# Transformer layer: windowed sink attention, gated embedding, convolved FFN, two layer norms

A Trainium2 kernel in raw Bass, and a series of changes to it. Each change is traced through the code, then its result is given.

The kernel works through the sequence in `NCH` = 2 chunks of `T` = 1024 rows, each held as `TT` = 8 tiles of 128 rows. In the attention part a call of `pair` overlaps up to three stages on the engines: the query projection of the next head pair, the logits of the current one and the probability-value product of the previous one. Operands of the matmuls, apart from those of the probability-value product, are split into a high part, copied by ACT, and a low part, formed by DVE or GpSimd, and PE accumulates three products of them in PSUM. DVE adds the position bias and takes the row maximum together with the sink, ACT applies the exponential, and GpSimd normalises. Semaphores, some of which start with a credit from `CREDIT`, order the engines against each other, and `own()`, a DVE drain, orders DVE's dependent instructions among themselves.

## The inputs

The reference program's inputs, by name, type and shape:

~~~text
x: float32 [1, 2048, 1024]
p: float32 [1, 1, 2048, 256]
attn_w_qkv: float32 [1, 1024, 1280]
attn_b_qkv: float32 [1, 1280]
attn_sinks: float32 [1, 16]
attn_w_o: float32 [1, 1024, 1024]
mlstm_w_in: float32 [0, 1024, 3088]
mlstm_b_gates: float32 [0, 16]
mlstm_w_out: float32 [0, 1024, 1024]
ln1_g: float32 [1, 1024]
ln1_b: float32 [1, 1024]
ffn_w_up: float32 [1, 1024, 5632]
ffn_conv_w: float32 [1, 3, 5632]
ffn_conv_b: float32 [1, 5632]
ffn_w_down: float32 [1, 2816, 1024]
ple_w: float32 [1, 256, 1024]
ple_gate_w: float32 [1, 1024, 1024]
ple_gate_b: float32 [1, 1024]
ln2_g: float32 [1, 1024]
ln2_b: float32 [1, 1024]
~~~

## The kernel

This version passes the check below. Parts that the changes do not touch are left out, as marked.

~~~python
from contextlib import ExitStack
import concourse.bass as bass
from concourse import mybir
F32 = mybir.dt.float32
F32R = mybir.dt.float32r
ALU = mybir.AluOpType
ACT = mybir.ActivationFunctionType
P = 128
SEQ, D = 2048, 1024
HEADS, KV, HD = 16, 2, 64
FF, PLE = 2816, 256
T = 1024
NCH = SEQ // T
TT = T // P
KT = D // P
HALF = 512
PAIRS = HEADS // KV
NF = FF // P
GROUPS = NF // 2
ALPHA = 2.0 ** 0.25
EPS = 1e-5
MASKED = -1e30
U_K, U_V, U_Q, U_O, U_P, U_G, U_F = 0, 1, 2, 10, 18, 20, 28
UNITS = U_F + 3 * NF
RAW_COUNT = (1 + 10 + (UNITS - 12) // 2, 1 + (UNITS - 12) // 2)
def build(nc, x, p, w_qkv, b_qkv, sinks, w_o, ln1_g, ln1_b, w_up, conv_w, conv_b, w_down,
          ple_w, gate_w, gate_b, ln2_g, ln2_b, out):
    x_v = x.rearrange("b (c t p) d -> (b c) p t d", t=TT, p=P)
    p_v = p.rearrange("l b (c t p) d -> (l b c) p t d", t=TT, p=P)
    out_v = out.rearrange("b (c t p) d -> (b c) t p d", t=TT, p=P)
    wqkv_v = w_qkv.rearrange("l (k p) n -> (l p) k n", p=P)
    wo_v = w_o.rearrange("l (two k p) n -> l two p k n", two=KV, p=HD)
    wup_v = w_up.rearrange("l (k p) n -> (l p) k n", p=P)
    wdn_v = w_down.rearrange("l (f p) n -> (l p) f n", p=P)
    wg_v = gate_w.rearrange("l (k p) n -> (l p) k n", p=P)
    wp_v = ple_w.rearrange("l (k p) n -> (l p) k n", p=P)
    with ExitStack() as ctx:
        base = 16512
        ctx.enter_context(nc.sbuf_tensor("arena", [P, (nc.sbuf_usable_end - base) // 4 - 16], F32))
        taken = [base]
        def at(name, shape, dt, offset):
            return nc.alloc_sbuf_tensor_at(name, shape, dt, offset=offset)
        def room(nbytes):
            o = taken[0]
            taken[0] += (nbytes + 31) // 32 * 32
            assert taken[0] <= nc.sbuf_usable_end
            return o
        def small(name, shape, dt=F32):
            n = 4
            for s in shape[1:]:
                n *= s
            return at(name, shape, dt, room(n))
# ... lines 53 to 87 left out
        stride = 4 * (T + P)
        kT = [at(f"kT{i}", [P, T + P], F32R, kv0 + stride * i) for i in range(2)]
        v = at("v", [P, TT + 1, P], F32, kv0 + stride * 2)
        bias = at("bias", [P, 2, 2, 2 * P], F32, kv0 + stride * 3 + 4 * P)
        wplace = [(w01, w01 + 4096), (w01 + 8192, w01 + 12288),
                  (kv0 + 4 * P, kv0 + stride + 4 * P), (kv0 + 2 * stride + 4 * P, kv0 + 3 * stride + 4 * P)]
        wst = [[at(f"w{s}{'hl'[i]}", [P, 1024], F32R, wplace[s][i]) for i in range(2)] for s in range(4)]
        ident = small("ident", [P, P])
        cw = small("cw", [P, NF, 2, 4])
        cwt = small("cwt", [P, 2, 4])
        h_tail = small("h_tail", [P, NF, 2, 2])
        cols = small("cols", [P, 26])
        bq8 = small("bq8", [P, PAIRS])
        slopes = small("slopes", [P, PAIRS, 2])
        sink_b = small("sink_b", [P, 2, PAIRS])
        nslope = small("nslope", [P, 2])
        nsink_b = small("nsink_b", [P, 2, PAIRS])
        psink = small("psink", [P, 2])
        pnsink = small("pnsink", [P, 2])
        first = small("first", [P, 1])
        negm = small("negm", [P, TT, 2])
        den = small("den", [P, TT, 2])
        smx = small("smx", [P, TT, 2])
        esink = small("esink", [P, TT, 2])
        rden = small("rden", [P, TT, 2])
        stats = small("stats", [P, 2, 2, 6])
        mv = small("mv", [P, TT, 2])
        rstd = small("rstd", [P, TT, 1])
        mhalf = small("mhalf", [P, 1])
        nmr = small("nmr", [P, TT, 1])
        ps = [ctx.enter_context(nc.psum_tensor(f"ps{i}", [P, HALF], F32)) for i in range(8)]
        def sem(name):
            return ctx.enter_context(nc.semaphore(name))
# ... lines 121 to 148 left out
        CREDIT = {"w_lo": 1, "up_ps": 3, "q_sum": 2, "q_lo": 2, "qk_done": 5, "logits_ok": 1,
                  "pv_done": 2, "o_lo": 2, "act_lo": 1, "h_ok": 4, "conv_done": 1, "down_ps": 1,
                  "down_acc": 4, "stored": 1}
        CR = CREDIT
        def raw_of(u):
            return 0 if u == 0 or 2 <= u <= 11 else (1 if u == 1 else (u + 1) % 2)
        def raw_turn(u):
            if u < 2:
                return 0
            if u <= 11:
                return u - 1
            return 11 + (u - 13) // 2 if raw_of(u) == 0 else 1 + (u - 12) // 2
# ... lines 161 to 169 left out
        def split(slot):
            return wst[slot]
        def as_k(w):
            return w[:, :].rearrange("p (k m) -> p k m", k=KT)
        def as_2(w):
            return w[:, :].rearrange("p (k n) -> p k n", k=2)
        def wait_apart(eng, s, value):
            eng.wait_ge(s, value)
            eng.sem_inc(waited, 1)
        def f32(ap):
            return ap.bitcast(F32)
        block = ctx.enter_context(nc.Block())
        @block.sync
        def _(sp):
# ... lines 184 to 189 left out
            def queries(j, w_lo_least):
                wait_apart(sp, w_lo, w_lo_least)
                d = as_k(raw[0])
                for h in range(2):
                    sp.dma_start(d[:, :, h * HD:(h + 1) * HD],
                                 wqkv_v[:, :, bass.ds((j + h * PAIRS) * HD, HD)]).then_inc(raw_in[0], 16)
            def moving_rows(u, wv, k, h, w_lo_least):
                r = raw_of(u)
# ... lines 198 to 214 left out
            with sp.Fori(0, NCH) as c:
# ... lines 216 to 225 left out
                out_rows(1, n0 + U_O + 1)
                wait_apart(sp, q_lo, 2 * PAIRS * (c + 1) + CR["q_lo"])
                out_rows(2, n0 + U_V + 1)
                out_rows(3, n0 + U_O + 2)
                wait_apart(sp, q_ps, 2 * PAIRS * (c + 1))
                sp.dma_start(p_in[:, :, :], p_v[c, :, :, :]).then_inc(p_in_ok, 16)
                wait_apart(sp, pv_done, 8 * PAIRS * (c + 1) + CR["pv_done"])
                sp.dma_start(y[:, :, :], x_v[c, :, :, :]).then_inc(y_in, 16)
                out_rows(4, n0 + U_O + 3)
# ... lines 235 to 264 left out
        def _(pe):
# ... lines 266 to 269 left out
            def mm3(o, a, b, start, stop):
                pe.matmul(o, a[0], b[0], start=start, stop=False, skip_group_check=True)
                pe.matmul(o, a[0], b[1], start=False, stop=False, skip_group_check=True)
                return pe.matmul(o, a[1], b[0], start=False, stop=stop, skip_group_check=True)
# ... lines 274 to 308 left out
            def v_turn(c):
                for h in range(2):
                    pe.wait_ge(v_sum, c * 2 + h + 1)
                    for i in range(4):
                        last = pe.transpose(ps[6 + h][:, i * P:(i + 1) * P],
                                            v_tmp[:, (4 * h + i) * P:(4 * h + i + 1) * P], ident[:, :])
                    last.then_inc(v_turned, 1)
            def pair(c, j, par, q, qk, pv, other=None):
                J = c * PAIRS + j
                w = split((par + 1) % 2)
                for b in range(TT):
                    half, slot = b // 4, b % 2
                    if pv:
                        pe.wait_ge(prob_ok, (J - 1) * 8 + b + 1)
                        if b >= 2:
                            pe.wait_ge(probT_ok[slot], (J - 1) * 4 + b // 2)
                        for kt in range(2):
                            for h in range(2):
                                last = pe.transpose(ps[4 + slot][:, (2 * kt + h) * P:(2 * kt + h + 1) * P],
                                                    logit[:, b, h, kt * P:(kt + 1) * P], ident[:, :])
                        last.then_inc(prob_turned, 1)
                    if qk:
                        if b % 4 == 0:
                            pe.wait_ge(q_lo, J * 2 + half + 1 + CR["q_lo"])
                        pe.wait_ge(logits_ok, J * 8 + b + CR["logits_ok"])
                        for n, (a, e) in enumerate(((0, 0), (0, 1), (1, 0))):
                            for h in range(2):
                                last = pe.matmul(ps[h][:, 0:2 * P],
                                                 qT[a][h * HD:(h + 1) * HD, b * P:(b + 1) * P],
                                                 kT[e][h * HD:(h + 1) * HD, b * P:(b + 2) * P],
                                                 start=n == 0, stop=n == 2, skip_group_check=True)
                        last.then_inc(qk_done, 1)
                    if q:
                        if b == 0:
                            pe.wait_ge(w_lo, c * UNITS + U_Q + j + 2 + CR["w_lo"])
                        if b % 4 == 0:
                            pe.wait_ge(q_sum, (J + 1) * 2 + half - 1 + CR["q_sum"])
                        for k in (2 * (b % 4), 2 * (b % 4) + 1):
                            last = mm3(ps[2 + half][:, :], [as_k(w[i])[:, k, :] for i in range(2)],
                                       [xT[i][:, k, half * HALF:(half + 1) * HALF] for i in range(2)],
                                       k == 0, k == KT - 1)
                        if b % 4 == 3:
                            last.then_inc(q_ps, 1)
                    if other:
                        other(b)
                    if pv:
                        pe.wait_ge(probT_ok[slot], (J - 1) * 4 + b // 2 + 1)
                        if b % 4 == 0:
                            pe.wait_ge(o_lo, (J - 1) * 2 + half - 1 + CR["o_lo"])
                        for h in range(2):
                            for kt in range(2):
                                last = pe.matmul(ps[6 + half][h * HD:(h + 1) * HD, (b % 4) * P:(b % 4 + 1) * P],
                                                 v[:, b + kt, h * HD:(h + 1) * HD], probT[:, slot, kt, h, :],
                                                 start=kt == 0, stop=kt == 1, skip_group_check=True)
                        last.then_inc(pv_done, 1)
            def rows_part(c, u, lhs, kk, k, tiles, first, last_k, done, before=None):
                w = split(slot_of(u))
                for t in tiles:
# ... lines 367 to 370 left out
                    if last_k:
                        last.then_inc(done, 1)
                return last
            def rows_unit(c, u, lhs, k0, a, first, last_k, done, before=None, between=None):
                pe.wait_ge(w_lo, c * UNITS + u + 1 + CR["w_lo"])
                for kk in range(2):
# ... lines 377 to 393 left out
            def down(c, g, wl, last_group=False):
# ... lines 395 to 398 left out
                G = (c * GROUPS + g) * 16
# ... lines 400 to 407 left out
                                   [w[i][:, h * HALF:(h + 1) * HALF] for i in range(2)], s == 0, s == 1)
                    last.then_inc(down_ps, 1)
            with pe.Fori(0, NCH) as c:
                pe.wait_ge(cols_ok, 3)
                pe.wait_ge(down_acc, c * GROUPS * 16 + CR["down_acc"])
                for n in range(8):
                    x_turn(c, n)
                project_k(c)
                pe.wait_ge(x_lo, (c + 1) * 16)
                project_v(c)
                pe.wait_ge(k_sum, (c + 1) * 2)
                pair(c, -1, 1, True, False, False)
                v_turn(c)
                pe.wait_ge(k_lo, (c + 1) * 2)
                pair(c, 0, 0, True, True, False)
                wait_apart(pe, v_ok, (c + 1) * 2)
                with pe.Fori(0, 3) as i:
                    pair(c, i * 2 + 1, 1, True, True, True)
                    pair(c, i * 2 + 2, 0, True, True, True)
                pair(c, 7, 1, False, True, True)
                pe.wait_ge(q_sum, (c + 1) * 2 * PAIRS + CR["q_sum"])
                pe.wait_ge(logits_ok, (c + 1) * 8 * PAIRS + CR["logits_ok"])
                pe.wait_ge(w_lo, c * UNITS + U_O + 2 + CR["w_lo"])
                def first_units(b):
                    k = b // 2
                    rows_part(c, U_O + k // 2, oT, k % 2, k, (2 * (b % 2), 2 * (b % 2) + 1), k == 0, False, wo_ps)
                pair(c, 8, 0, False, False, True, first_units)
                for i in range(2):
                    rows_unit(c, U_O + i, oT, 2 * i, 1, i == 0, False, wo_ps,
                              lambda t: pe.wait_ge(o_lo, (c + 1) * 2 * PAIRS + CR["o_lo"] - (t < 7)) if i == 0 else None)
                pe.wait_ge(o_lo, (c + 1) * 2 * PAIRS + CR["o_lo"])
                for a in range(2):
                    for i in range(2, 4):
                        rows_unit(c, U_O + i, oT, 2 * i, a, False, i == 3, wo_ps)
                for a in range(2):
                    for i in range(4):
                        rows_unit(c, U_O + 4 + i, oT, 2 * i, a, i == 0, i == 3, wo_ps,
                                  (lambda t: pe.wait_ge(wo_acc, c * 16 + t + 1)) if i == 0 else None)
                    if a == 0:
                        pe.wait_ge(p_in_ok, (c + 1) * 16)
# ... lines 448 to 457 left out
                        def before(t):
                            if h == 0 and t >= 4:
                                pe.wait_ge(wo_acc, c * 16 + 8 + t + 1)
                            if h == 1:
                                pe.wait_ge(ple_ok, c * 16 + t + 1)
# ... lines 463 to 477 left out
                def turn_between(k):
                    if k > 0:
                        for n in ([3 + k] if k <= 4 else [2 * k - 2, 2 * k - 1]):
                            x1_turn(n)
                    pe.wait_ge(x1_lo, c * 16 + k + 1)
# ... lines 483 to 505 left out
                def group(g):
                    w = c * UNITS + (g - 1) * 6 + U_F + 4 + 1 + CR["w_lo"]
                    up(c, {"w": w}, c * NF + g * 2)
                    down(c, g - 1, w + 3)
                    up(c, {"w": w + 4}, c * NF + g * 2 + 1)
# ... lines 511 to 514 left out
        def _(sc):
# ... lines 516 to 522 left out
            sc.dma_start(rows[8:16, 2, :], ln1_b.rearrange("l (n q) -> (l n) q", q=P)).then_inc(const_in, 16)
            sc.dma_start(rows[16:24, 2, 0:HD], bq[0:PAIRS, :]).then_inc(const_in, 16)
            sc.dma_start(rows[16:24, 2, HD:P], bq[PAIRS:2 * PAIRS, :]).then_inc(const_in, 16)
            sc.dma_start(rows[24:25, 2, :], b_qkv[:, D:D + P]).then_inc(const_in, 16)
            sc.dma_start(rows[25:26, 2, :], b_qkv[:, D + P:D + 2 * P]).then_inc(const_in, 16)
            sc.dma_start(sink_b[:, :, :].rearrange("p a j -> p (a j)"), sinks[0, :].partition_broadcast(P)).then_inc(const_in, 16)
            sc.sem_inc(h_ok, CR["h_ok"])
            sc.sem_inc(stored, CR["stored"])
# ... lines 531 to 536 left out
            def high_of(c, u, freed):
                high(c, u, c * RAW_COUNT[raw_of(u)] + raw_turn(u), freed)
            def up_used(F, a):
                return up_ps, F * 4 + a * 2 + 2 + CR["up_ps"]
            def down_used(G):
                return down_ps, (G + 1) * 16 + CR["down_ps"]
            def rows_used(c, u):
                if U_P <= u < U_G:
                    return ple_ps, c * 16 + (u - U_P + 1) * 8
                i, s, a = (u - U_O, wo_ps, 0) if u < U_P else (u - U_G, gate_ps, 6)
                return (s, c * 16 + (i // 4 + 1) * 8) if i % 4 == 3 else (rows_done, c * 12 + a + i - i // 4 + 1)
            def copy(o, i):
                return sc.activation(o, i, ACT.Copy)
            def pair(c, j, par, q, qk, pv):
                J = c * PAIRS + j
                for b in range(TT):
                    if pv and b == 4:
                        out_high(J - 1, j - 1, 0)
                    if pv and b % 2 == 1:
                        sc.wait_ge(prob_turned, (J - 1) * 8 + b + 1)
                        sc.wait_ge(pv_done, (J - 1) * 8 + b - 1 + CR["pv_done"])
                        copy(probT[:, 1, :, :, :].rearrange("p a h q -> p (a h q)"), ps[5][:, :]).then_inc(probT_ok[1], 1)
                    if b == 0 and pv:
                        exps(J - 1, TT - 1)
                    if b > 0 and qk:
                        exps(J, b - 1)
                    if b == 1 and qk:
                        q_high(J, 1)
                    if b == 5 and q:
                        q_high(J + 1, 0)
                    if b == 2 and qk:
                        sc.wait_ge(raw_in[0], (c * RAW_COUNT[0] + j + U_Q + 2) * 32)
                        sc.wait_ge(q_ps, (J + 1) * 2)
                        copy(split(par)[0][:, :], raw[0][:, :]).then_inc(w_hi, 1)
                if pv:
                    out_high(J - 1, j - 1, 1)
            def q_high(J, half):
                m = J * 2 + half
                sc.wait_ge(q_sum, m + 1 + CR["q_sum"])
                sc.wait_ge(qk_done, (J - 1) * 8 + half * 4 + 4 + CR["qk_done"])
                copy(qT[0][:, half * HALF:(half + 1) * HALF], q_tmp[:, half * HALF:(half + 1) * HALF]).then_inc(q_hi, 1)
            def out_high(J, j, g):
                sc.wait_ge(pv_done, J * 8 + 4 * g + 4 + CR["pv_done"])
                copy(oT[0][:, j, g * HALF:(g + 1) * HALF], ps[6 + g][:, :]).then_inc(o_hi, 1)
            def exps(J, b):
                sc.wait_ge(logits_ok, J * 8 + b + 1 + CR["logits_ok"])
# ... lines 583 to 588 left out
            with sc.Fori(0, NCH) as c:
                high_of(c, U_K, up_used(c * NF - 1, 0))
                high_of(c, U_V, up_used(c * NF - 1, 1))
                for n in range(16):
                    h, k = n // 8, n % 8
                    sc.wait_ge(x_turned, c * 16 + n + 1)
                    copy(xT[0][:, k, h * HALF:(h + 1) * HALF], ps[(4, 5, 6, 7, 0, 1)[n % 6]][:, :]).then_inc(x_hi, 1)
                for h in range(2):
                    sc.wait_ge(k_sum, c * 2 + h + 1)
                    copy(kT[0][:, P + h * HALF:P + (h + 1) * HALF], k_tmp[:, h * HALF:(h + 1) * HALF]).then_inc(k_hi, 1)
                high_of(c, U_Q, (k_ps, (c + 1) * 2))
                high_of(c, U_Q + 1, (v_ps, (c + 1) * 2))
# ... lines 601 to 607 left out
                for i in range(2):
                    copy(kT[i][:, 0:P], f32(kT[i][:, T:T + P]))
                copy(v[:, 0, :], v[:, TT, :]).then_inc(kv_kept, 1)
                sc.wait_ge(kv_kept, c + 1)
                high_of(c, U_O + 2, None)
# ... lines 613 to 615 left out
                for n in range(4):
                    k, h = n // 2, n % 2
                    sc.wait_ge(p_turned, c * 4 + n + 1)
                    copy(pT[0][:, k, h * HALF:(h + 1) * HALF], ps[n][:, :]).then_inc(p_hi, 1)
                for u in (U_P, U_P + 1, U_G, U_G + 1):
                    high_of(c, u, rows_used(c, u - 4))
                for h in range(2):
                    for t in range(TT):
                        sc.wait_ge(ple_ps, c * 16 + h * 8 + t + 1)
                        copy(ple[:, t, h * HALF:(h + 1) * HALF], ps[t][:, :]).then_inc(ple_ok, 1)
                    high_of(c, U_G + 2 + h, rows_used(c, U_P + h))
                for n in range(16):
                    h, k = n // 8, n % 8
                    sc.wait_ge(x1_sum, c * 16 + n + 1)
                    copy(xT[0][:, k, h * HALF:(h + 1) * HALF], half_tmp[:, n % 2, :]).then_inc(x1_hi, 1)
                def sigmoids(h, a):
                    for t in range(4 * a, 4 * a + 4):
                        sc.wait_ge(gate_sum, c * 16 + h * 8 + t + 1)
                        sc.activation(gate[:, t, :], gate[:, t, :], ACT.Sigmoid).then_inc(gate_sig, 1)
                sigmoids(0, 0)
                for i in range(4, 7):
                    high_of(c, U_G + i, rows_used(c, U_G + i - 4))
                sigmoids(0, 1)
                high_of(c, U_G + 7, rows_used(c, U_G + 3))
                sigmoids(1, 0)
                high_of(c, U_F, rows_used(c, U_G + 6))
                high_of(c, U_F + 1, rows_used(c, U_G + 7))
                sigmoids(1, 1)
                def copy_h(F, a):
                    for h in range(2):
                        sc.wait_ge(up_ps, F * 4 + a * 2 + h + 1 + CR["up_ps"])
                        if a == 0 and h == 0:
                            sc.wait_ge(conv_done, F + CR["conv_done"])
                        copy(hb[:, a, 2 + h * HALF:2 + (h + 1) * HALF], ps[2 * a + h][:, :]).then_inc(h_ok, 1)
                def do_gelu(F):
                    sc.wait_ge(conv_g, F + 1)
                    sc.activation(gelu[:, :], conv[:, 0, :], ACT.Gelu_apprx_tanh).then_inc(gelu_ok, 1)
                def do_act(F, s, G):
                    sc.wait_ge(prod_ok, F + 1)
                    sc.wait_ge(down_ps, G * 16 + CR["down_ps"])
                    copy(act[0][:, s, :], prod[:, :]).then_inc(act_hi, 1)
                def ffn_high(g, i):
                    u = U_F + 4 + i
                    if i in (2, 3):
                        freed = down_used(c * GROUPS + g - 2)
# ... lines 661 to 663 left out
                F = c * NF
# ... lines 665 to 677 left out
                def group(g, last):
                    F = c * NF + g * 2
                    ffn_high(g, 2)
                    ffn_high(g, 3)
                    copy_h(F, 0)
                    ffn_high(g, 4)
                    copy_h(F, 1)
                    ffn_high(g, 5)
                    do_gelu(F)
                    do_act(F, 0, c * GROUPS + g)
                    if last:
                        high_of(c, UNITS - 2, None)
                        high_of(c, UNITS - 1, None)
                    copy_h(F + 1, 0)
                    if not last:
                        ffn_high(g + 1, 0)
                        copy_h(F + 1, 1)
                        ffn_high(g + 1, 1)
                        do_gelu(F + 1)
                        do_act(F + 1, 1, c * GROUPS + g)
                    else:
                        do_gelu(F + 1)
                        copy_h(F + 1, 1)
                        for s, ok, done in ((slice(0, HALF), prod_half, act_hi_half), (slice(HALF, T), prod_ok, act_hi)):
                            sc.wait_ge(ok, c + 1 if ok is prod_half else F + 2)
                            copy(act[0][:, 1, s], prod[:, s]).then_inc(done, 1)
                with sc.Fori(1, GROUPS - 1) as g:
                    group(g, False)
                group(GROUPS - 1, True)
                def store(t):
                    sc.wait_ge(ln2_ok, c * 8 + t + 1)
                    sc.dma_start(out_v[c, t, :, :], y[:, t, :]).then_inc(stored, 16)
                for t in range(TT):
                    sc.wait_ge(ln2_stat, c * 8 + t + 1)
                    sc.activation(y[:, t, :], y[:, t, :], ACT.Identity, bias=nmr[:, t, :],
                                  scale=rstd[:, t, :]).then_inc(ln2_z, 1)
                    if t >= 2:
                        store(t - 2)
                store(TT - 2)
                store(TT - 1)
            sc.wait_ge(stored, NCH * TT * 16 + CR["stored"])
        @block.vector
        def _(ve):
# ... lines 721 to 725 left out
            def own():
                ve.drain()
            def copy(o, i):
                return ve.tensor_copy(o, i)
            ve.memset(first[:, :], MASKED)
            ve.memset(h_tail[:, :, :, :], 0.0)
            for i in range(PAIRS):
                for h in range(2):
                    ve.memset(slopes[:, i, h:h + 1], 2.0 ** (-8.0 * (i + h * PAIRS + 1) / HEADS))
            for i in range(2):
                ve.wait_ge(turned, i + 1)
                for a in range(2):
                    ve.tensor_copy(cw[:, :, :, 2 * i + a].rearrange("p f g -> p g f"),
                                   ps[i][:, 44 * a:44 * a + 44].rearrange("p (g f) -> p g f", g=2)).then_inc(cols_ok, 1 if a else 0) \
                        if a else ve.tensor_copy(cw[:, :, :, 2 * i + a].rearrange("p f g -> p g f"),
                                                 ps[i][:, 44 * a:44 * a + 44].rearrange("p (g f) -> p g f", g=2))
            ve.wait_ge(turned, 3)
            copy(cols[:, :], ps[2][:, 0:26]).then_inc(cols_ok, 1)
            own()
            ve.tensor_scalar(nsink_b[:, :, :], sink_b[:, :, :], -1.0, None, ALU.mult)
            ve.tensor_scalar(bq8[:, :], cols[:, 16:24], HD ** -0.5, None, ALU.mult)
            def q_add(J, j, half):
                m = J * 2 + half
                ve.wait_ge(q_lo, m - 1 + CR["q_lo"])
                ve.wait_ge(q_ps, m + 1)
                ve.tensor_scalar(q_tmp[:, half * HALF:(half + 1) * HALF], ps[2 + half][:, :], HD ** -0.5,
                                 bq8[:, bass.ds(j, 1)], ALU.mult, ALU.add).then_inc(q_sum, 1)
            def out_low(J, j, g):
                ve.wait_ge(o_hi, J * 2 + g + 1)
                ve.tensor_tensor(oT[1][:, j, g * HALF:(g + 1) * HALF], ps[6 + g][:, :],
                                 f32(oT[0][:, j, g * HALF:(g + 1) * HALF]), ALU.subtract).then_inc(o_lo, 1)
            def inverse(J, g):
                s = slice(2 * g, 2 * g + 2)
                ve.wait_ge(exp_done, J * 4 + g + 1)
                ve.tensor_tensor(den[:, s, :], den[:, s, :], esink[:, s, :], ALU.add)
                own()
                ve.reciprocal(rden[:, s, :], den[:, s, :]).then_inc(rden_ok, 1)
            def bias_first(j):
                copy(nslope[:, :], slopes[:, j, :])
                own()
                for h in range(2):
                    ve.scalar_tensor_tensor(bias[:, 0, h, :], negdist[:, :], nslope[:, h:h + 1],
                                            mask[:, 0, :], ALU.mult, ALU.add)
            def bias_rest(j):
                own()
                copy(psink[:, :], sink_b[:, :, j])
                copy(pnsink[:, :], nsink_b[:, :, j])
                for h in range(2):
                    ve.scalar_tensor_tensor(bias[:, 1, h, :], negdist[:, :], nslope[:, h:h + 1],
                                            mask[:, 1, :], ALU.mult, ALU.add)
                own()
            def pair(c, j, par, q, qk, pv, pv2):
                J = c * PAIRS + j
                for b in range(TT):
                    slot = b % 2
                    if pv and slot == 0:
                        ve.wait_ge(prob_turned, (J - 1) * 8 + b + 1)
                        ve.wait_ge(pv_done, (J - 1) * 8 + b - 1 + CR["pv_done"])
                        copy(probT[:, 0, :, :, :].rearrange("p a h q -> p (a h q)"), ps[4][:, :]).then_inc(probT_ok[0], 1)
                    if pv and b == 4:
                        out_low(J - 1, j - 1, 0)
                    if qk:
                        wait_apart(ve, qk_done, J * 8 + b + 1 + CR["qk_done"])
                        for h in range(2):
                            last = ve.tensor_tensor_reduce(logit[:, b, h, :], ps[h][:, 0:2 * P],
                                                           bias[:, min(b, 1), h, :], -1.0, pnsink[:, h:h + 1],
                                                           ALU.add, ALU.min, negm[:, b, h:h + 1])
                        last.then_inc(logits_ok, 1)
                    if b == 0 and qk:
                        q_add(J, j, 1)
                    if pv2 and b == 0:
                        out_low(J - 2, j - 2, 1)
                    if b == 4 and q:
                        q_add(J + 1, j + 1, 0)
                    if b == 2 and q:
                        bias_first(j + 1)
                    if pv and b == 1:
                        inverse(J - 1, 3)
                    if qk and b % 2 == 1:
                        if b > 1:
                            inverse(J, b // 2 - 1)
                        else:
                            own()
                        ve.tensor_tensor(smx[:, b - 1:b + 1, :], negm[:, b - 1:b + 1, :],
                                         psink[:, :].unsqueeze(1).to_broadcast([P, 2, 2]), ALU.add).then_inc(sink_arg, 1)
                if q:
                    bias_rest(j + 1)
            def ln_stats(c, t):
                for h in range(2):
                    ve.bn_stats(stats[:, t % 2, h, :], y[:, t, h * HALF:(h + 1) * HALF])
                own()
                return ve.bn_aggr(mv[:, t, :], stats[:, t % 2, :, :])
            def conv_taps(a, o, n):
                ve.tensor_scalar(conv[:, a, o:o + n], hb[:, a, o + 2:o + n + 2], cwt[:, a, 2:3], cwt[:, a, 3:4],
                                 ALU.mult, ALU.add)
                for w in (1, 0):
                    own()
                    last = ve.scalar_tensor_tensor(conv[:, a, o:o + n], hb[:, a, o + w:o + n + w], cwt[:, a, w:w + 1],
                                                   conv[:, a, o:o + n], ALU.mult, ALU.add)
                return last
            def ffn_tile_last(c, F):
                copy(cwt[:, :, :], cw[:, NF - 1, :, :])
# ... lines 828 to 831 left out
                for h in range(2):
# ... lines 833 to 836 left out
                    if h == 0:
                        ve.wait_ge(gelu_ok, F + 1)
                        ve.wait_ge(act_lo, F + CR["act_lo"])
                    ve.tensor_tensor(prod[:, s], gelu[:, s], conv[:, 1, s], ALU.mult).then_inc(prod_ok if h else prod_half, 1)
                    if h:
                        copy(h_tail[:, NF - 1, :, :], hb[:, :, T:T + 2]).then_inc(conv_done, 1)
                        ve.wait_ge(act_hi, F + 1)
                    else:
                        ve.wait_ge(act_hi_half, c + 1)
                    ve.tensor_tensor(act[1][:, 1, s], prod[:, s], f32(act[0][:, 1, s]),
                                     ALU.subtract).then_inc(act_lo if h else act_half, 1)
            def ffn_tile(c, f, F, between):
                copy(cwt[:, :, :], cw[:, f, :, :])
                copy(hb[:, :, 0:2], h_tail[:, f, :, :])
                own()
                for a in range(2):
# ... lines 853 to 856 left out
                    else:
                        between(0, 2)
                copy(h_tail[:, f, :, :], hb[:, :, T:T + 2]).then_inc(conv_done, 1)
                own()
                ve.wait_ge(gelu_ok, F + 1)
                ve.wait_ge(act_lo, F + CR["act_lo"])
                ve.tensor_tensor(prod[:, :], gelu[:, :], conv[:, 1, :], ALU.mult).then_inc(prod_ok, 1)
                between(2, 16)
            with ve.Fori(0, NCH) as c:
# ... lines 866 to 871 left out
                for h in range(2):
                    s = slice(h * HALF, (h + 1) * HALF)
                    ve.wait_ge(k_ps, c * 2 + h + 1)
                    ve.tensor_scalar(k_tmp[:, s], ps[2 + h][:, :], cols[:, 24:25], None, ALU.add).then_inc(k_sum, 1)
                for h in range(2):
                    s = slice(h * HALF, (h + 1) * HALF)
# ... lines 878 to 880 left out
                for h in range(2):
                    ve.wait_ge(v_ps, c * 2 + h + 1)
                    ve.tensor_scalar(v_tmp[:, h * HALF:(h + 1) * HALF], ps[4 + h][:, :], cols[:, 25:26], None,
                                     ALU.add).then_inc(v_sum, 1)
                wait_apart(ve, masks_ok, (c + 1) * 5)
                pair(c, -1, 1, True, False, False, False)
                for h in range(2):
                    ve.wait_ge(v_turned, c * 2 + h + 1)
                    copy(v[:, 1 + 4 * h:5 + 4 * h, :].rearrange("p t d -> p (t d)"), ps[6 + h][:, :]).then_inc(v_ok, 1)
                pair(c, 0, 0, True, True, False, False)
                pair(c, 1, 1, True, True, True, False)
# ... lines 892 to 900 left out
                def residual(n):
                    h, t = n // 8, n % 8
                    s = slice(h * HALF, (h + 1) * HALF)
                    ve.wait_ge(wo_ps, c * 16 + n + 1)
                    ve.scalar_tensor_tensor(y[:, t, s], y[:, t, s], ALPHA, ps[t][:, :], ALU.mult,
                                            ALU.add).then_inc(wo_acc, 1)
                def norm(t):
                    ve.wait_ge(ln1_rstd, c * 8 + t + 1)
                    ve.tensor_scalar(y[:, t, :], y[:, t, :], mv[:, t, 0:1], rstd[:, t, :],
                                     ALU.subtract, ALU.mult).then_inc(z_ok, 1)
                def norms(a):
                    for t in range(4 * a, 4 * a + 4):
# ... lines 913 to 929 left out
                def x1_add(n):
# ... lines 931 to 933 left out
                    ve.tensor_scalar(half_tmp[:, n % 2, :], ps[4 + n % 4][:, :], cols[:, n % 8:n % 8 + 1],
                                     cols[:, 8 + n % 8:9 + n % 8], ALU.mult, ALU.add).then_inc(x1_sum, 1)
                x1_add(0)
                for n in range(16):
# ... lines 938 to 945 left out
                for h in range(2):
                    s = slice(h * HALF, (h + 1) * HALF)
                    for a in range(2):
                        tiles = range(4 * a, 4 * a + 4)
                        for t in tiles:
                            ve.wait_ge(gate_ps, c * 16 + h * 8 + t + 1)
                            ve.tensor_tensor(gate[:, t, :], ps[t][:, :], gate_bb[:, s], ALU.add).then_inc(gate_sum, 1)
                        for t in tiles:
                            ve.wait_ge(gate_sig, c * 16 + h * 8 + t + 1)
                            ve.tensor_tensor(gate[:, t, :], gate[:, t, :], ple[:, t, s], ALU.mult)
                        own()
                        for t in tiles:
                            ve.wait_ge(x1_rows, c * 8 + t + 1)
                            ve.scalar_tensor_tensor(y[:, t, s], y[:, t, s], ALPHA, gate[:, t, :],
                                                    ALU.mult, ALU.add).then_inc(gate_acc, 1)
                        own()
                def nothing(a, b):
                    pass
                def down_add(g):
                    def some(a, b):
                        for n in range(a, b):
                            t, h = n // 2, n % 2
                            s = slice(h * HALF, (h + 1) * HALF)
                            ve.wait_ge(down_ps, (c * GROUPS + g) * 16 + n + 1 + CR["down_ps"])
                            ve.tensor_tensor(y[:, t, s], y[:, t, s], ps[4 + n % 4][:, :], ALU.add).then_inc(down_acc, 1)
                    return some
                ffn_tile(c, 0, c * NF, nothing)
# ... lines 973 to 980 left out
                def scale(t):
                    ve.wait_ge(ln2_z, c * 8 + t + 1)
                    ve.tensor_tensor(y[:, t, :], y[:, t, :], g2_b[:, :], ALU.mult).then_inc(ln2_scaled, 1)
                for t in range(TT):
                    last_add(2 * t, 2 * t + 2)
# ... lines 986 to 991 left out
        def _(gp):
# ... lines 993 to 1004 left out
            def low_of(c, u):
                r, w = raw_of(u), split(slot_of(u))
                gp.wait_ge(w_hi, c * UNITS + u + 1)
                gp.tensor_tensor(w[1][:, :], raw[r][:, :], f32(w[0][:, :]), ALU.subtract).then_inc(w_lo, 1)
            def q_low(J, half):
                s = slice(half * HALF, (half + 1) * HALF)
                gp.wait_ge(q_hi, J * 2 + half + 1)
                gp.tensor_tensor(qT[1][:, s], q_tmp[:, s], f32(qT[0][:, s]), ALU.subtract).then_inc(q_lo, 1)
            def inverse_deviation(c, t, var_ok):
                wait_apart(gp, var_ok, c * 8 + t + 1)
                gp.tensor_scalar(rstd[:, t, :], mv[:, t, 1:2], EPS, None, ALU.add)
                gp.drain()
                return gp.tensor_tensor(rstd[:, t, :], rstd[:, t, :], mhalf[:, :], ALU.pow)
            def normalise(J, g):
                gp.wait_ge(rden_ok, J * 4 + g + 1)
                for b in (2 * g, 2 * g + 1):
                    gp.tensor_tensor(logit[:, b, :, :], logit[:, b, :, :],
                                     rden[:, b, :].unsqueeze(2).to_broadcast([P, 2, 2 * P]), ALU.mult).then_inc(prob_ok, 1)
            def pair(c, j, par, q, qk, pv):
                J = c * PAIRS + j
                if pv:
                    normalise(J - 1, 3)
                if qk:
                    q_low(J, 1)
                if qk:
                    w = split(par)
                    gp.wait_ge(w_hi, c * UNITS + U_Q + j + 3)
                    gp.tensor_tensor(w[1][:, :], raw[0][:, :], f32(w[0][:, :]), ALU.subtract).then_inc(w_lo, 1)
                    normalise(J, 0)
                if q:
                    q_low(J + 1, 0)
                if qk:
                    normalise(J, 1)
                    normalise(J, 2)
            with gp.Fori(0, NCH) as c:
# ... lines 1040 to 1042 left out
                gp.iota(negdist[:, :], pattern=[[1, 2 * P]], base=-P, channel_multiplier=-1,
                        allow_small_or_imprecise_dtypes=True).then_inc(masks_ok, 1)
                gp.memset(mask[:, :, :], 0.0).then_inc(masks_ok, 1)
                wait_apart(gp, masks_ok, c * 5 + 2)
                gp.affine_select(out=mask[:, :, :], in_=mask[:, :, :], compare_op=ALU.is_ge, fill=MASKED, base=P,
# ... lines 1048 to 1051 left out
                wait_apart(gp, masks_ok, c * 5 + 4)
                gp.tensor_scalar(mask[:, 0, 0:P], mask[:, 0, 0:P], first[:, :], None, ALU.add).then_inc(masks_ok, 1)
                for u in (U_Q, U_Q + 1):
                    low_of(c, u)
# ... lines 1056 to 1073 left out
                for t in range(TT):
# ... lines 1075 to 1077 left out
                    gp.drain()
                    gp.tensor_tensor(y[:, t, :], y[:, t, :], b1_b[:, :], ALU.add).then_inc(x1_rows, 1)
                    if t >= 4:
                        low_of(c, U_G + t)
                low_of(c, U_F)
                low_of(c, U_F + 1)
                def act_low(F, s):
                    gp.wait_ge(act_hi, F + 1)
                    gp.tensor_tensor(act[1][:, s, :], prod[:, :], f32(act[0][:, s, :]), ALU.subtract).then_inc(act_lo, 1)
                def ffn_low(g, i):
                    u = U_F + 4 + i
                    w = split(slot_of(u))
                    gp.wait_ge(w_hi, c * UNITS + U_F + 4 + (g - 1) * 6 + i + 1)
                    gp.tensor_tensor(w[1][:, :], raw[raw_of(u)][:, :], f32(w[0][:, :]), ALU.subtract).then_inc(w_lo, 1)
                F = c * NF
# ... lines 1093 to 1098 left out
                def group(g, last):
                    F = c * NF + g * 2
                    for i in range(2, 6):
                        ffn_low(g, i)
                    act_low(F, 0)
                    if last:
                        low_of(c, UNITS - 2)
                        low_of(c, UNITS - 1)
                    else:
                        ffn_low(g + 1, 0)
                        ffn_low(g + 1, 1)
                        act_low(F + 1, 1)
# ... lines 1111 to 1113 left out
                def shift(t):
                    gp.wait_ge(ln2_scaled, c * 8 + t + 1)
                    gp.tensor_tensor(y[:, t, :], y[:, t, :], b2_b[:, :], ALU.add).then_inc(ln2_ok, 1)
                for t in range(TT):
                    inverse_deviation(c, t, ln2_var)
# ... lines 1119 to 1124 left out
_INS = ["x", "p", "attn_w_qkv", "attn_b_qkv", "attn_sinks", "attn_w_o", "ln1_g", "ln1_b", "ffn_w_up", "ffn_conv_w",
        "ffn_conv_b", "ffn_w_down", "ple_w", "ple_gate_w", "ple_gate_b", "ln2_g", "ln2_b"]
def kernel(**inputs):
# ... lines 1128 to 1132 left out
    for name in _INS:
        a = np.ascontiguousarray(inputs[name])
        arrays[f"in_{name}"] = a
        args.append(nc.dram_tensor(f"in_{name}", a.shape, mybir.dt.from_np(a.dtype), kind="ExternalInput").ap())
    args.append(nc.dram_tensor("result", (1, SEQ, D), F32, kind="ExternalOutput").ap())
# ... lines 1138 to 1141 left out
~~~

## The check

Each version is built for the chip and then run in the instruction-level simulator with its race detector on. The run must end, and the outputs must be finite and agree with the reference within bounds. A version can fail by a data race (a PSUM bank conflict among them), a semaphore race, a deadlock, NaN or inf, wrong values, a read of memory that it has not written, or a refusal by the build. The simulator fills memory that was never written with NaN and refuses most reads of bytes that still belong to an earlier tile.

## Change 1, to the kernel above

~~~diff
--- before.py
+++ after.py
@@ -100,8 +100,7 @@
         bq8 = small("bq8", [P, PAIRS])
         slopes = small("slopes", [P, PAIRS, 2])
         sink_b = small("sink_b", [P, 2, PAIRS])
-        nslope = small("nslope", [P, 2])
-        nsink_b = small("nsink_b", [P, 2, PAIRS])
+        pslope = small("pslope", [P, 2])
         psink = small("psink", [P, 2])
         pnsink = small("pnsink", [P, 2])
         first = small("first", [P, 1])
@@ -420,7 +419,7 @@
                 v_turn(c)
                 pe.wait_ge(k_lo, (c + 1) * 2)
                 pair(c, 0, 0, True, True, False)
-                wait_apart(pe, v_ok, (c + 1) * 2)
+                pe.wait_ge(v_ok, (c + 1) * 2)
                 with pe.Fori(0, 3) as i:
                     pair(c, i * 2 + 1, 1, True, True, True)
                     pair(c, i * 2 + 2, 0, True, True, True)
@@ -742,7 +741,6 @@
             ve.wait_ge(turned, 3)
             copy(cols[:, :], ps[2][:, 0:26]).then_inc(cols_ok, 1)
             own()
-            ve.tensor_scalar(nsink_b[:, :, :], sink_b[:, :, :], -1.0, None, ALU.mult)
             ve.tensor_scalar(bq8[:, :], cols[:, 16:24], HD ** -0.5, None, ALU.mult)
             def q_add(J, j, half):
                 m = J * 2 + half
@@ -760,19 +758,16 @@
                 ve.tensor_tensor(den[:, s, :], den[:, s, :], esink[:, s, :], ALU.add)
                 own()
                 ve.reciprocal(rden[:, s, :], den[:, s, :]).then_inc(rden_ok, 1)
-            def bias_first(j):
-                copy(nslope[:, :], slopes[:, j, :])
+            def bias_of(j):
                 own()
-                for h in range(2):
-                    ve.scalar_tensor_tensor(bias[:, 0, h, :], negdist[:, :], nslope[:, h:h + 1],
-                                            mask[:, 0, :], ALU.mult, ALU.add)
-            def bias_rest(j):
+                copy(pslope[:, :], slopes[:, j, :])
+                copy(psink[:, :], sink_b[:, :, j])
                 own()
-                copy(psink[:, :], sink_b[:, :, j])
-                copy(pnsink[:, :], nsink_b[:, :, j])
-                for h in range(2):
-                    ve.scalar_tensor_tensor(bias[:, 1, h, :], negdist[:, :], nslope[:, h:h + 1],
-                                            mask[:, 1, :], ALU.mult, ALU.add)
+                ve.tensor_scalar(pnsink[:, :], psink[:, :], -1.0, None, ALU.mult)
+                for a in range(2):
+                    for h in range(2):
+                        ve.scalar_tensor_tensor(bias[:, a, h, :], negdist[:, :], pslope[:, h:h + 1],
+                                                mask[:, a, :], ALU.mult, ALU.add)
                 own()
             def pair(c, j, par, q, qk, pv, pv2):
                 J = c * PAIRS + j
@@ -782,6 +777,8 @@
                         ve.wait_ge(prob_turned, (J - 1) * 8 + b + 1)
                         ve.wait_ge(pv_done, (J - 1) * 8 + b - 1 + CR["pv_done"])
                         copy(probT[:, 0, :, :, :].rearrange("p a h q -> p (a h q)"), ps[4][:, :]).then_inc(probT_ok[0], 1)
+                    if pv2 and b == 0:
+                        out_low(J - 2, j - 2, 1)
                     if pv and b == 4:
                         out_low(J - 1, j - 1, 0)
                     if qk:
@@ -793,12 +790,8 @@
                         last.then_inc(logits_ok, 1)
                     if b == 0 and qk:
                         q_add(J, j, 1)
-                    if pv2 and b == 0:
-                        out_low(J - 2, j - 2, 1)
                     if b == 4 and q:
                         q_add(J + 1, j + 1, 0)
-                    if b == 2 and q:
-                        bias_first(j + 1)
                     if pv and b == 1:
                         inverse(J - 1, 3)
                     if qk and b % 2 == 1:
@@ -809,7 +802,7 @@
                         ve.tensor_tensor(smx[:, b - 1:b + 1, :], negm[:, b - 1:b + 1, :],
                                          psink[:, :].unsqueeze(1).to_broadcast([P, 2, 2]), ALU.add).then_inc(sink_arg, 1)
                 if q:
-                    bias_rest(j + 1)
+                    bias_of(j + 1)
             def ln_stats(c, t):
                 for h in range(2):
                     ve.bn_stats(stats[:, t % 2, h, :], y[:, t, h * HALF:(h + 1) * HALF])
~~~

The change merges bias_first and bias_rest into bias_of at the end of pair, derives pnsink from psink, moves one out_low ahead of the qk_done wait and makes PE's v_ok wait plain. Two things are to be checked: whether bias_of's drains order pslope, psink, pnsink and bias against their readers in pair, and whether the v_ok wait before pe.Fori still holds back the matmuls that read v.

`bias_of` begins with `own()`, which is `ve.drain()`; the PSUM page of the Trainium skill states that a drain waits for the engine to go fully idle. The ending pair's `tensor_tensor_reduce` and `smx` instructions, which read `bias`, `pnsink` and `psink`, are therefore finished before the copies. The second `own()` separates the copies into `pslope` and `psink` from the negation and the four `scalar_tensor_tensor` that read them. The third separates `pnsink` and `bias` from the next pair.

DVE's copies into `v` raise `v_ok` twice per chunk, to the (c + 1) * 2 that PE awaits. `pair(c, 0, 0, True, True, False)` has `pv` False; the matmuls that take `v[:, b + kt, h * HD:(h + 1) * HD]` stand in the loop and after it, behind `pe.wait_ge(v_ok, (c + 1) * 2)`.

The moved `out_low(J - 2, j - 2, 1)` needs ACT's `out_high` from the end of pair j - 1, which needs the eight `pv_done` of that pair. It needs nothing that DVE issues after it in pair j, so no circle forms.

Verdict: it passes the check.

Result: the version passed the check.

## Change 2, to the kernel above

~~~diff
--- before.py
+++ after.py
@@ -774,6 +774,7 @@
                     ve.scalar_tensor_tensor(bias[:, 1, h, :], negdist[:, :], nslope[:, h:h + 1],
                                             mask[:, 1, :], ALU.mult, ALU.add)
                 own()
+                ve.tensor_scalar(pnsink[:, :], psink[:, :], -1.0, None, ALU.mult)
             def pair(c, j, par, q, qk, pv, pv2):
                 J = c * PAIRS + j
                 for b in range(TT):
~~~

The change adds, after the closing own() of bias_rest, a tensor_scalar that writes pnsink again as the negated psink. Two things are to be checked: whether the copy into psink has completed before the new tensor_scalar reads it, and whether the new write of pnsink has completed before tensor_tensor_reduce in the next pair reads it.

`copy(psink[:, :], sink_b[:, :, j])` stands ahead of the closing `own()`, and the new `tensor_scalar` stands behind it. The drain finishes the copy into `psink`, and the earlier copy into `pnsink` too, before the new instruction starts. The first place holds.

The new write has no `then_inc`, and no `own()` follows it before `pnsink` is next read. In chunk 0, `pair(c, -1, 1, True, False, False, False)` ends with it. DVE then waits on `v_turned`, makes two copies into `v`, and enters `pair(c, 0, 0, True, True, False, False)`. At b = 0 it waits on `qk_done`, and `tensor_tensor_reduce` reads `pnsink[:, h:h + 1]`. Both waits are on PE's work. The last `own()` passed lies before the write.

The Trainium skill's page VectorE: DVE Perf Modes says that issue order does not make a same-engine read after write safe. The read is thus unordered against the write, a data race on `pnsink`. A chip would not be harmed, because the instruction rewrites the negated sinks that `pnsink` already holds.

Verdict: it fails with a data race.

Result: the version failed with a data race.

~~~text
RaceCondition: Single-core race (core 0)
READ(pnsink_107) without proper synchronization with prior op WRITE(pnsink_107) which is DVE instruction #56, but this READ is only synchronized with DVE instructions through #55.
Prior Instruction I-5240 : DVE TensorScalarPtr out=[dt.float32@pnsink_107_set:[[2, 128], [1, 2]]] in=[dt.float32@psink_106_set:[[2, 128], [1, 2]], -1] op0=AluOpType.mult reverse0=False op1=AluOpType.bypass reverse1=False apply_transpose=False is_tensor_scalar_addr=False is_scalar_tensor_tensor=False is_tensor_tensor_scan=False negate_second_output=False 
[cut]
~~~

## Change 3, on top of change 1

~~~diff
--- before.py
+++ after.py
@@ -419,7 +419,7 @@
                 v_turn(c)
                 pe.wait_ge(k_lo, (c + 1) * 2)
                 pair(c, 0, 0, True, True, False)
-                pe.wait_ge(v_ok, (c + 1) * 2)
+                wait_apart(pe, v_ok, (c + 1) * 2)
                 with pe.Fori(0, 3) as i:
                     pair(c, i * 2 + 1, 1, True, True, True)
                     pair(c, i * 2 + 2, 0, True, True, True)
~~~

The change turns PE's plain wait on v_ok before pe.Fori back into wait_apart, which follows the wait with a sem_inc on waited, and keeps bias_of. Two things are to be checked: whether the v_ok wait completes before any matmul in the loop reads v, and whether bias_of's drains order pslope, psink, pnsink and bias against their reads and writes in pair.

`wait_apart` issues `eng.wait_ge(s, value)` first and `eng.sem_inc(waited, 1)` second, where the version it starts from has the plain wait. DVE raises `v_ok` once for each of its two copies into `v`, giving 2 in chunk 0 and 4 in chunk 1, which is (c + 1) * 2. Those copies need `v_turned`, raised by `v_turn`, which PE issues before the wait, so the count is reached. `pair(c, 0, 0, True, True, False)` reads no `v`, and the loop's first `pair` holds the first matmuls that do. They stay behind the wait.

In a pair with `q` and `qk`, DVE issues 16 `tensor_tensor_reduce`, which read `bias` and `pnsink`, and 4 `smx` instructions, which read `psink`. `bias_of` follows them, and its first `own()` finishes them before anything is overwritten. The second stands between the copies into `pslope` and `psink` and the five instructions that read those. The third finishes `pnsink` and all four blocks of `bias` before the next pair's b = 0 reads `bias[:, 0, h, :]`. Each of these dependences crosses a drain.

Verdict: it passes the check.

Result: the version passed the check.
